# Two-layer hybrid of gated, convolutional and attention branches with output projections

A Trainium2 kernel in Tile, and a series of changes to it. Each change is traced through the code, then its result is given.

The kernel runs two layers over 2048 tokens of width 1024, passing intermediate results through DRAM tiles such as `d_x1`, `d_v2`, `d_g2` and `d_o2`. Products with the weights keep precision by splitting each operand into a float32r high part and a remainder, accumulated in PSUM banks such as those of tags `A` and `C`. The second layer's attention is cut into 24 units, two halves for each of 12 heads, whose steps (`score1`, `score2`, `maxima`, `exp1`, `exp2`, `put1`, `put2`, `sums`) are registered with `at_time` and called in sorted order. That order is the program order: the framework derives the data dependencies from it, so a read called before a write sees the old contents. Tiles of one tag share a fixed number of slots, and `P1`, `PC` and the value buffer `VB` are reused by hand from one unit or head to another.

## The inputs

The reference program's inputs, by name, type and shape:

~~~text
x: float32 [1, 2048, 1024]
ln_in_g: float32 [1024]
ln_in_b: float32 [1024]
w_in: float32 [1, 1024, 2816]
gmlp_ln_g: float32 [1, 256]
gmlp_ln_b: float32 [1, 256]
w_spatial: float32 [1, 4, 128, 128]
b_spatial: float32 [1, 4, 128]
conv_w: float32 [1, 31, 256]
conv_b: float32 [1, 256]
conv_ln_g: float32 [1, 256]
conv_ln_b: float32 [1, 256]
attn_sink: float32 [1, 8]
rel_bias: float32 [32, 8]
w_out: float32 [1, 1024, 1024]
post_ln_g: float32 [1, 1024]
post_ln_b: float32 [1, 1024]
norm_pre_g_2: float32 [1024]
w_in_2: float32 [1024, 4096]
conv_w_2: float32 [3, 256]
w_out_2: float32 [1024, 1024]
norm_post_g_2: float32 [1024]
~~~

## The kernel

This version passes the check below. Parts that the changes do not touch are left out, as marked.

~~~python
import itertools
import math
from contextlib import ExitStack
import numpy as np
import concourse.bass as bass
import concourse.tile as tile
from concourse import mybir
from concourse._compat import with_exitstack
from concourse.masks import make_identity
F = mybir.dt.float32
R = mybir.dt.float32r
I = mybir.dt.int32
AF = mybir.ActivationFunctionType
OP = mybir.AluOpType
AX = mybir.AxisListType
S = 2048
D = 1024
NEG = -1e30
ALPHA = 2.0 ** 0.25
GELU_C = math.sqrt(2.0 / math.pi)
@with_exitstack
def tile_hybrid(
    ctx: ExitStack,
    tc: tile.TileContext,
# ... lines 25 to 29 left out
):
# ... lines 31 to 35 left out
    P = ctx.enter_context(tc.tile_pool(name="sb", bufs=1))
    dram = ctx.enter_context(tc.tile_pool(name="dram", bufs=1, space=bass.MemoryType.DRAM))
    psum = ctx.enter_context(tc.tile_pool(name="psum", bufs=1, space=bass.MemoryType.PSUM))
    BANKS = {"A": 3, "B": 2, "C": 2, "D": 1}
    def bank(tag):
        return psum.tile([128, 512], F, tag=tag, name="ps" + tag, bufs=BANKS[tag])
    def big(name, ty=F):
        return P.tile([128, 4096], ty, tag="big", name=name, bufs=10)
    def t2(name, ty=F):
        return P.tile([128, 512], ty, tag="t2", name=name, bufs=7)
    def wt(tag, ty, bufs):
        return P.tile([128, 8, 128], ty, tag=tag, name=tag, bufs=bufs)
    def small(name, shape, bufs=1):
        return P.tile(shape, F, tag=name, name=name, bufs=bufs)
    def dma(dst, src):
        nc.sync.dma_start(dst, src)
    def col(ap, n, name):
        t = small(name, [128, n])
        dma(t, ap.rearrange("(e p) -> p e", p=128))
        return t
    def row(dst, ap):
        n = dst.shape[-1]
        dma(dst, bass.AP(tensor=ap.tensor, offset=ap.offset, ap=[[0, dst.shape[0]], [1, n]]))
    def sub_lo(eng, dst, src, hi):
        eng.tensor_tensor(dst, src, hi.bitcast(F), op=OP.subtract)
    def copy(dst, src, **kw):
        nc.scalar.activation(dst, src, AF.Copy, **kw)
    def transpose4(pt, src):
        for t in range(4):
            nc.tensor.transpose(pt[:, t * 128:t * 128 + 128], src(t), ident)
    ident = small("ident", [128, 128])
    make_identity(nc, ident)
    mhalf = small("mhalf", [128, 4])
    nc.vector.memset(mhalf, -0.5)
    def rsqrt(dst, v, tmp):
        n = v.shape[1]
        nc.gpsimd.tensor_tensor(dst, v, mhalf[:, :n], op=OP.pow)
        nc.vector.tensor_tensor(tmp, dst, dst, op=OP.mult)
        nc.vector.scalar_tensor_tensor(tmp, tmp, -0.5, v, op0=OP.mult, op1=OP.mult)
        nc.vector.scalar_tensor_tensor(dst, tmp, 1.5, dst, op0=OP.add, op1=OP.mult)
    def rsqrt_dve(dst, v, tmp):
        nc.vector.tensor_scalar(tmp.bitcast(I), v.bitcast(I), 1, None, op0=OP.logical_shift_right)
        nc.vector.tensor_scalar(dst.bitcast(I), tmp.bitcast(I), -1, 0x5F3759DF, op0=OP.mult, op1=OP.add)
        for _ in range(3):
            nc.vector.tensor_tensor(tmp, dst, dst, op=OP.mult)
            nc.vector.scalar_tensor_tensor(tmp, tmp, -0.5, v, op0=OP.mult, op1=OP.mult)
            nc.vector.scalar_tensor_tensor(dst, tmp, 1.5, dst, op0=OP.add, op1=OP.mult)
    def dt(name, shape):
        return dram.tile(shape, F, name=name)
    d_qhi, d_qlo = dt("d_qhi", [512, S]), dt("d_qlo", [512, S])
    d_khi, d_klo = dt("d_khi", [128, S]), dt("d_klo", [128, S])
    d_v1 = dt("d_v1", [16, 128, 256])
    d_gu = dt("d_gu", [256, S])
    d_sp, d_yb, d_bg = dt("d_sp", [256, S]), dt("d_yb", [256, S]), dt("d_bg", [256, S])
    d_cg = dt("d_cg", [512, S])
    d_x1 = dt("d_x1", [S, D])
    d_q2hi, d_q2lo = dt("d_q2hi", [768, S]), dt("d_q2lo", [768, S])
    d_k2hi, d_k2lo = dt("d_k2hi", [768, S]), dt("d_k2lo", [768, S])
    d_v2, d_v2f = dt("d_v2", [S, 12, 128]), dt("d_v2f", [S, 12, 64])
    d_g2, d_cv2, d_o2 = dt("d_g2", [768, S]), dt("d_cv2", [256, S]), dt("d_o2", [768, S])
    d_bias = dt("d_bias", [128, 4096])
    rstd_s = small("rstd_s", [128, 16])
    nmr_s = small("nmr_s", [128, 16])
    def split_weights(ap):
        raw, hi, lo = wt("wraw", F, 1), wt("whi", R, 3), wt("wlo", R, 3)
        dma(raw, ap.rearrange("(k p) c -> p k c", p=128))
        copy(hi, raw)
        sub_lo(nc.gpsimd, lo, raw, hi)
        return hi, lo
    def group(w, cols, rhs, by_chunk=False):
        n = len(cols)
        if by_chunk:
            wps = [split_weights(w[:, c0:c0 + 128]) for c0 in cols]
        for i in range(4 * n):
            c, e = divmod(i, n) if by_chunk else (i % 4, i // 4)
            if not by_chunk and c == 0:
                wp = split_weights(w[:, cols[e]:cols[e] + 128])
            hi, lo = wps[e] if by_chunk else wp
            xh, xl = rhs[c]
            ps = bank("A")
            for k in range(8):
                nc.tensor.matmul(ps, hi[:, k], xh[:, k], start=k == 0, stop=False)
                nc.tensor.matmul(ps, hi[:, k], xl[:, k], start=False, stop=False)
                nc.tensor.matmul(ps, lo[:, k], xh[:, k], start=False, stop=k == 7)
            yield c, e, slice(c * 512, c * 512 + 512), ps
    def silu2(dst, ps):
        t = t2("t")
        nc.scalar.activation(t, ps, AF.Tanh, scale=0.5)
        nc.vector.scalar_tensor_tensor(dst if dst is not None else t, t, 1.0, ps, op0=OP.add, op1=OP.mult)
        return t
    def gelu2(dst, ps):
        u = t2("u")
        nc.scalar.activation(u, ps, AF.Square)
        nc.vector.tensor_scalar(u, u, 0.044715, 1.0, op0=OP.mult, op1=OP.add)
        nc.vector.tensor_tensor(u, u, ps, op=OP.mult)
        nc.scalar.activation(u, u, AF.Tanh, scale=GELU_C)
        nc.vector.scalar_tensor_tensor(dst, u, 1.0, ps, op0=OP.add, op1=OP.mult)
    def token_norm(tag, chunk, eps, btag):
        st, mv = small(tag + "st", [128, 4, 6], 2), small(tag + "mv", [128, 4, 2], 2)
        ve, tmp, rs = small(tag + "ve", [128, 4], 2), small(tag + "vt", [128, 4], 2), small(tag + "rs", [128, 4], 2)
        pts = []
        for hf in range(2):
            pt = bank(btag)
            for t in range(2):
                for e in range(2):
# ... lines 141 to 148 left out
        def normed(dst, t):
            nc.vector.tensor_scalar(dst, pts[t // 2][:, (t % 2) * 256:(t % 2) * 256 + 256], mv[:, t, 0:1], rs[:, t:t + 1], op0=OP.subtract, op1=OP.mult)
        return normed
    XT, XC = [], []
    def load_x(c):
        xc = big("xc").rearrange("p (t d) -> p t d", t=4)
        for t in range(4):
            dma(xc[:, t], x[c * 512 + t * 128:c * 512 + t * 128 + 128])
        XC.append(xc)
# ... lines 158 to 161 left out
    def first_gates():
        for _ in range(3):
            c, e, cs, ps = next(first)
            t = silu2(None, ps)
            dma(d_bg[e * 128:e * 128 + 128, cs] if e < 2 else d_cg[0:128, cs], t)
# ... lines 167 to 198 left out
    def glu(e, cs, ps):
        t = t2("t")
        nc.scalar.activation(t, ps, AF.Tanh, scale=0.5)
        nc.vector.scalar_tensor_tensor(y2[:, e, cs], t, 1.0, y2[:, e, cs], op0=OP.add, op1=OP.mult)
# ... lines 203 to 257 left out
    def behind(units, each=1):
        for u in units:
            yield u
            for _ in range(each):
                next(conv, None)
# ... lines 263 to 286 left out
    def put_q(rows, cs, ps):
        hi, lo = t2("qh", R), t2("ql", R)
        copy(hi, ps, scale=0.125)
        nc.vector.scalar_tensor_tensor(lo, ps, 0.125, hi.bitcast(F), op0=OP.mult, op1=OP.subtract)
        dma(d_qhi[rows, cs], hi.bitcast(F))
        dma(d_qlo[rows, cs], lo.bitcast(F))
# ... lines 293 to 351 left out
    def last_gates(n):
        for _ in range(n):
            c, e, cs, ps = next(last)
            t = silu2(None, ps)
            dma(d_cg[128 + e * 128:256 + e * 128, cs], t)
# ... lines 357 to 361 left out
    def split_wout(dst, raw, w, hf):
        raw = raw.rearrange("p (k c) -> p k c", k=8)
        hi, lo = (big(q, R).rearrange("p (k c) -> p k c", k=8) for q in ("woh", "wol"))
        src = w[:, hf * 512:hf * 512 + 512].rearrange("(k p) c -> p k c", p=128)
        for j in range(4):
            js = slice(2 * j, 2 * j + 2)
            dma(raw[:, js], src[:, js])
            copy(hi[:, js], raw[:, js])
            sub_lo(nc.vector if j % 2 else nc.gpsimd, lo[:, js], raw[:, js], hi[:, js])
        dst[0].append(hi)
        dst[1].append(lo)
    def out_proj(hf, mh, ml, wo, tag):
        ps = bank(tag)
        hi, lo = wo[0][hf], wo[1][hf]
        for k in range(8):
            nc.tensor.matmul(ps, mh[:, k], hi[:, k], start=k == 0, stop=False)
            nc.tensor.matmul(ps, mh[:, k], lo[:, k], start=False, stop=False)
            nc.tensor.matmul(ps, ml[:, k], hi[:, k], start=False, stop=k == 7)
        return ps
    T = [big("arena%d" % i) for i in range(6)]
    bias = T[0][:, 0:3072].rearrange("p (h k) -> p h k", h=8)
    ag, ab, pg, pb = T[0][:, 3072:4096], T[1][:, 3072:4096], T[5][:, 2048:3072], T[5][:, 3072:4096]
    XR = [T[5][:, 0:1024], T[5][:, 1024:2048], T[2][:, 3072:4096]]
# ... lines 385 to 387 left out
    def band(b):
        k0, k1 = max(b - 1, 0), min(b + 1, 15)
        return k0, k1 - k0 + 1
    def attn_load(b):
# ... lines 392 to 394 left out
        A = T[3 + b % 2]
        Y = A[:, 0:1024].rearrange("p (h t) -> p h t", h=8)
        XX = A[:, 1024:1792].rearrange("p (v t) -> p v t", v=2)
        KL = A[:, 1792:2176]
# ... lines 399 to 406 left out
    def val_load(b):
        k0, nk = band(b)
        bsl = slice(b * 128, b * 128 + 128)
        A = T[3 + b % 2]
        V = A[:, 2176:2944].rearrange("p (t d) -> p t d", t=3)
        cg, sy = A[:, 2944:3456], A[:, 3456:3968].rearrange("p (e t) -> p e t", e=4)
        dma(V[:, :nk], d_v1[k0:k0 + nk].rearrange("t p d -> p t d"))
        dma(cg.rearrange("p (e t) -> p e t", e=4), d_cg[:, bsl].rearrange("(e p) t -> p e t", p=128))
        dma(sy[:, 0:2], d_sp[:, bsl].rearrange("(e p) t -> p e t", p=128))
        dma(sy[:, 2:4], d_yb[:, bsl].rearrange("(e p) t -> p e t", p=128))
        return V.bitcast(R), cg, sy
    def scores1(b, loaded):
        k0, nk = band(b)
        n, ko = nk * 128, (k0 - (b - 1)) * 128
        Y, XX, KL = loaded
# ... lines 422 to 432 left out
        for q in range(2):
            g = slice(4 * q, 4 * q + 4)
            nc.vector.tensor_tensor(m[:, g], m[:, g], sink[:, g], op=OP.max)
            nc.vector.tensor_tensor(es[:, g], sink[:, g], m[:, g], op=OP.subtract)
            nc.vector.tensor_scalar(m[:, g], m[:, g], -1.0, None, op0=OP.mult)
            for h in range(4 * q, 4 * q + 4):
                nc.scalar.activation(s[:, h, :n], s[:, h, :n], AF.Exp, bias=m[:, h:h + 1], accum_out=dn[:, h:h + 1])
# ... lines 440 to 445 left out
    def values1(b, s, loaded):
        k0, nk = band(b)
        V, cg, sy = loaded
        mh, ml = wt("whi", R, 3), wt("wlo", R, 3)
        mix = t2("mix")
        for kv in range(2):
            po = bank("D")
            for kt in range(nk):
                pt = bank("B")
                transpose4(pt, lambda g: s[:, 4 * kv + g, kt * 128:kt * 128 + 128])
                th, tl = t2("pTh", R), t2("pTl", R)
                copy(th, pt)
                sub_lo(nc.vector, tl, pt, th)
                vv = V[:, kt, kv * 128:kv * 128 + 128]
                nc.tensor.matmul(po, vv, th, start=kt == 0, stop=False)
                nc.tensor.matmul(po, vv, tl, start=False, stop=kt == nk - 1)
            ot = t2("ot")[0:64].rearrange("p (a b t) -> p a b t", a=2, b=2)
            p4 = po.rearrange("p (a b t) -> p a b t", a=2, b=2)
            copy(ot, p4[64:128])
            for pr in range(2):
                nc.vector.tensor_tensor(mix[pr * 64:pr * 64 + 64, kv * 256:kv * 256 + 256].rearrange("p (a t) -> p a t", a=2), p4[0:64, :, pr], ot[:, :, pr], op=OP.add)
        nc.vector.tensor_tensor(mix, mix, cg, op=OP.mult)
        for q, sc_, src in ((0, 0.25, sy), (1, 0.5, mix.rearrange("p (e t) -> p e t", e=4))):
            qs = slice(4 * q, 4 * q + 4)
            copy(mh[:, qs], src, scale=sc_)
            nc.vector.scalar_tensor_tensor(ml[:, qs], src, sc_, mh[:, qs].bitcast(F), op0=OP.mult, op1=OP.subtract)
        return mh, ml
    def output1(b, mixed):
        bsl = slice(b * 128, b * 128 + 128)
        xr = XR[b % 3]
        st, mv, sm = small("ost", [128, 2, 6], 2), small("omv", [128, 2], 2), small("osm", [128, 4], 2)
        for hf in range(2):
            ps = out_proj(hf, *mixed, wo, "C")
            hs = slice(hf * 512, hf * 512 + 512)
            nc.vector.tensor_tensor(xr[:, hs], xr[:, hs], ps, op=OP.add)
            nc.vector.bn_stats(st[:, hf], xr[:, hs])
        nc.vector.bn_aggr(mv, st.rearrange("p a b -> p (a b)"))
        nc.vector.tensor_scalar(sm[:, 0:1], mv[:, 1:2], 1e-5, None, op0=OP.add)
        rsqrt_dve(sm[:, 1:2], sm[:, 0:1], sm[:, 2:3])
        nc.vector.tensor_scalar(xr, xr, mv[:, 0:1], sm[:, 1:2], op0=OP.subtract, op1=OP.mult)
        nc.gpsimd.tensor_tensor(xr, xr, pg, op=OP.mult)
        nc.gpsimd.tensor_tensor(xr, xr, pb, op=OP.add)
        dma(d_x1[bsl], xr)
    def residual(b):
        xr = XR[b % 3]
        dma(xr, x[b * 128:b * 128 + 128])
        nc.scalar.activation(xr, xr, AF.Identity, bias=nmr_s[:, b:b + 1], scale=rstd_s[:, b:b + 1])
        nc.gpsimd.tensor_tensor(xr, xr, ag, op=OP.mult)
        nc.gpsimd.tensor_tensor(xr, xr, ab, op=OP.add)
    qk = attn_load(0)
    s_next = scores1(0, qk)
# ... lines 497 to 505 left out
    row(pb, post_ln_b[0])
    nc.vector.tensor_scalar(ag, ag, ALPHA, None, op0=OP.mult)
    nc.vector.tensor_scalar(ab, ab, ALPHA, None, op0=OP.mult)
    def r4(t):
        return t.rearrange("p (r i) -> p r i", r=4)
    def at(t, rs, w):
        return t[rs].rearrange("p (r i) -> p r i", r=4)[:, :, 128 * w:128 * w + 128]
    g2 = col(norm_pre_g_2, 8, "g2")
    HT = []
    def norm2(w):
        xc = big("xc2").rearrange("p (r d) -> p r d", r=4)
        src = d_x1[w * 512:w * 512 + 512].rearrange("(p r) d -> p r d", r=4)
        for r in range(4):
            dma(xc[:, r], src[:, r])
        hh, hl = (big(q, R).rearrange("p (k t) -> p k t", k=8) for q in ("hh", "hl"))
        ms, mq = small("ms", [128, 4], 2), small("mq", [128, 4, 2], 2)
        rs, tmp = small("hrs", [128, 4], 2), small("hvt", [128, 4], 2)
        for t in range(4):
            for q in range(2):
                nc.scalar.activation(hh[:, 2 * t + q], xc[:, t, q * 512:q * 512 + 512], AF.Square, accum_out=mq[:, t, q:q + 1])
        nc.vector.tensor_tensor(ms, mq[:, :, 0], mq[:, :, 1], op=OP.add)
        nc.vector.tensor_scalar(ms, ms, 1.0 / D, 1e-6, op0=OP.mult, op1=OP.add)
        rsqrt(rs, ms, tmp)
        for t in range(4):
            nc.vector.tensor_scalar(xc[:, t], xc[:, t], rs[:, t:t + 1], None, op0=OP.mult)
        for d in range(8):
            pt = bank("B")
# ... lines 533 to 536 left out
    def gates2(cols):
        for w, e, _, ps in group(w_in_2, cols, HT, True):
            t = silu2(None, ps)
            r0 = cols[e] - 2304
            dma(at(d_g2, slice(r0, r0 + 128), w), r4(t))
            yield
    def ahead(gen, n):
        for _ in range(n):
            next(gen)
# ... lines 546 to 573 left out
    for j in range(3):
        for c0, sc_, dhi, dlo in ((0, 0.125, d_q2hi, d_q2lo), (768, 1.0, d_k2hi, d_k2lo)):
            for w, e, ws, ps in group(w_in_2, (c0 + j * 256, c0 + j * 256 + 128), HT):
                sw, tt = rw2[:, step % 4], rw2[:, 4 + step % 4]
                step += 1
                hi, lo = t2("rhi", R), t2("rlo", R)
                for q in range(4):
                    copy(sw[(q ^ 1) * 32:(q ^ 1) * 32 + 32], ps[q * 32:q * 32 + 32])
                nc.vector.tensor_tensor(tt, ps, cs_t[:, 0, ws], op=OP.mult)
                nc.gpsimd.tensor_tensor(sw, sw, cs_t[:, 1, ws], op=OP.mult)
                nc.vector.tensor_tensor(tt, tt, sw, op=OP.add)
                copy(hi, tt, scale=sc_)
                nc.vector.scalar_tensor_tensor(lo, tt, sc_, hi.bitcast(F), op0=OP.mult, op1=OP.subtract)
                rsl = slice(j * 256 + e * 128, j * 256 + e * 128 + 128)
                dma(at(dhi, rsl, w), r4(hi).bitcast(F))
                dma(at(dlo, rsl, w), r4(lo).bitcast(F))
        for w, e, ws, ps in group(w_in_2, (1536 + j * 256, 1664 + j * 256), HT):
            vf = t2("vf")
            copy(vf, ps)
            pt = bank("B")
            transpose4(pt, lambda r: vf[:, r * 128:r * 128 + 128])
            vt = t2("vt2f")
            copy(vt, pt)
            dma(d_v2f[w * 512:w * 512 + 512, 4 * j + 2 * e:4 * j + 2 * e + 2].rearrange("(p r) h d -> p r h d", r=4), vt.rearrange("p (r h d) -> p r h d", r=4, h=2))
            for q in range(2):
                vt = t2("vt2", R)
                src = pt[:, q * 256:q * 256 + 256].rearrange("p (v d) -> p v d", v=4)
                v4 = vt.rearrange("p (v d) -> p v d", v=4)
                copy(v4[:, :, 64:128], src)
                sub_lo(nc.vector, v4[:, :, 0:64], src, v4[:, :, 64:128])
                dst = d_v2[w * 512:w * 512 + 512, 4 * j + 2 * e:4 * j + 2 * e + 2].rearrange("(p r) h d -> p r h d", r=4)[:, 2 * q:2 * q + 2]
                dma(dst, vt.rearrange("p (r h d) -> p r h d", r=2, h=2).bitcast(F))
    cw2, cw2r = small("cw2", [128, 2, 3]), t2("cw2r")[0:3, 0:256]
    dma(cw2r, conv_w_2)
    pt = bank("B")
    for e in range(2):
        nc.tensor.transpose(pt[:, e * 4:e * 4 + 3], cw2r[:, e * 128:e * 128 + 128], ident[:3, :3])
    nc.vector.tensor_copy(cw2, pt[:, 0:8].rearrange("p (e k) -> p e k", e=2)[:, :, 0:3])
    for j in range(2):
        u = big("u2").rearrange("p (k t) -> p k t", k=8)
        o = 3072 + j * 128
        for w, e, _, ps in group(w_in_2, (o, o + 512), HT):
            us = u[:, 2:6, 128 * w:128 * w + 128]
            if e == 0:
                copy(us, r4(ps))
            else:
                nc.vector.tensor_tensor(us, us, r4(ps), op=OP.mult)
        nc.vector.memset(u[:, 0:2, 0:1], 0.0)
        nc.vector.tensor_copy(u[:, 0:2, 1:512], u[:, 4:6, 0:511])
        for k in range(4):
            nc.vector.tensor_scalar(u[:, k], u[:, k], cw2[:, j, 0:1], None, op0=OP.mult)
            for i in (1, 2):
                nc.vector.scalar_tensor_tensor(u[:, k], u[:, k + i], cw2[:, j, i:i + 1], u[:, k], op0=OP.mult, op1=OP.add)
        for w, e, _, ps in group(w_in_2, (o + 256, o + 768), HT):
            ys = u[:, 0:4, 128 * w:128 * w + 128]
            if e == 0:
                nc.vector.tensor_tensor(ys, ys, r4(ps), op=OP.mult)
            else:
                t = silu2(None, ps)
                nc.vector.tensor_tensor(ys, ys, r4(t), op=OP.mult)
        dma(d_cv2[j * 128:j * 128 + 128], u[:, 0:4].rearrange("p r i -> p (r i)"))
    for _ in gates2((2688, 2816, 2944)):
        pass
    cst = wt("wraw", F, 1).rearrange("p a b -> p (a b)")
    mask1, same, dm, mask23 = cst[:, 0:256], cst[:, 256:384], cst[:, 384:388], cst[:, 512:1024]
    dma(mask1, c_mask1)
    dma(mask23, c_mask23)
    dma(cst[:, 256:388], c_same)
    YN, ZZ, VV = big("YN", R), big("ZZ", R), big("VV", R)
    VB = VV[:, 0:2048].rearrange("p (n d) -> p n d", n=16)
    split1 = VV[:, 2048:3072], VV[:, 3072:4096]
    VC = {}
    PA, PB = big("PA"), big("PB")
    P1 = [PA[:, 0:2048], PA[:, 2048:4096], PB[:, 0:2048]]
    gp2, rp2 = PB[:, 2048:3072], PB[:, 3072:4096]
    PC = [big("PC%d" % i) for i in range(3)]
    sums_t = wt("whi", F, 3).rearrange("p a b -> p (a b)")
    heads = {}
    def load_qk(h):
        hs = slice(h * 64, h * 64 + 64)
        odd = h % 2
        hr, lr = slice(odd * 64, odd * 64 + 64), slice(64 - odd * 64, 128 - odd * 64)
        YX = big("YX", R)
        Yp, Xp = YX[:, 0:2048], YX[:, 2048:4096]
        Yn, Zp = YN[:, odd * 2048:odd * 2048 + 2048], ZZ[:, (h // 2 % 2) * 2048:(h // 2 % 2) * 2048 + 2048]
        dma(Yp[hr].bitcast(F), d_q2hi[hs])
        dma(Yp[lr].bitcast(F), d_q2lo[hs])
        if not odd:
            dma(Zp.bitcast(F), d_k2lo[h * 64:h * 64 + 128])
        dma(Xp[0:64].bitcast(F), d_k2hi[hs])
        dma(Xp[64:128].bitcast(F), d_k2hi[hs])
        nc.vector.tensor_copy(Yn.rearrange("p (b r i) -> p b r i", r=4, i=32), Yp.bitcast(F).rearrange("p (r b i) -> p b r i", r=4, i=32))
        heads[h] = (Yp, Xp, Yn, Zp[hr], hr)
    def load_vc(h):
        VC[h] = wt("wlo", F, 3).rearrange("p a (b d) -> p (a b) d", b=2)
        for r in range(4):
            dma(VC[h][:, r * 4:r * 4 + 4], d_v2f[:, h].rearrange("(w p r) d -> r p w d", r=4, p=128)[r])
    def load_vb(h):
        for r in range(4):
            dma(VB[r * 32:r * 32 + 32].bitcast(F), d_v2[:, h].rearrange("(b i r) d -> r i b d", r=4, i=32)[r])
    tags = itertools.cycle('BBD')
    def exchange(dst, src):
        Z, C = small("Z", [128, 4, 2, 4], 2), small("C", [128, 4, 2, 4], 2)
        nc.vector.tensor_tensor(Z, src.unsqueeze(1).to_broadcast([128, 4, 2, 4]), dm.unsqueeze(2).unsqueeze(3).to_broadcast([128, 4, 2, 4]), op=OP.mult)
        pe = bank("D")[:, 0:32]
        nc.tensor.matmul(pe, same, Z.rearrange("p r w b -> p (r w b)"), start=True, stop=True)
        nc.vector.tensor_tensor(C, pe.rearrange("p (r w b) -> p r w b", r=4, w=2), dm.unsqueeze(1).unsqueeze(2).to_broadcast([128, 4, 2, 4]), op=OP.mult)
        nc.vector.tensor_reduce(dst, C, op=OP.add, axis=AX.X)
    class Unit:
        def __init__(self, u):
            self.u = u
            self.h, self.half = divmod(u, 2)
            self.w0 = 2 * self.half
            self.p1 = P1[u % 3].rearrange("p (b k) -> p b k", b=8)
            self.po = {}
        def pc(self, r, w):
            n0 = 128 * self.w0 + 128
            n, o = (n0, r * n0) if w == self.w0 else (n0 + 128, 4 * n0 + r * (n0 + 128))
            return PC[self.u % 3][:, o:o + n]
        def own1(self, i):
            return 0 if 8 * self.half + i else 128
        def score1(self, i):
            if i == 0:
# ... lines 697 to 699 left out
            b = 8 * self.half + i
            ps = bank("A")
            t0 = 0 if b else 1
            n = (2 - t0) * 128
            bsl = slice(b * 128, b * 128 + 128)
            ks = slice(b - 1 + t0, b + 1)
            nc.tensor.matmul(ps[:, :n], Yn[:, bsl], X4[:, ks], start=True, stop=False)
            nc.tensor.matmul(ps[:, :n], Yn[hr, bsl], Z4[:, ks], start=False, stop=True)
            nc.vector.tensor_tensor_reduce(
                out=self.p1[:, i, t0 * 128:256], in0=ps[:, :n], in1=mask1[:, t0 * 128:256], scale=1.0, scalar=-3e38,
                op0=OP.add, op1=OP.max, accum_out=self.X1[:, 0, i:i + 1])
        def score2(self, i):
            Yp, Xp, Yn, Zp, hr = heads[self.h]
            w, r = self.w0 + i // 4, i % 4
            ps = bank("A")
            n = 128 * w + 128
            qs = slice(r * 512 + w * 128, r * 512 + w * 128 + 128)
            nc.tensor.matmul(ps[:, :n], Yp[:, qs], Xp[:, r * 512:r * 512 + n], start=True, stop=False)
            nc.tensor.matmul(ps[:, :n], Yp[hr, qs], Zp[:, r * 512:r * 512 + n], start=False, stop=True)
            k = r * 2 + i // 4
            nc.vector.tensor_tensor_reduce(
                out=self.pc(r, w), in0=ps[:, :n], in1=mask23[:, 512 - n:512], scale=1.0, scalar=-3e38,
                op0=OP.add, op1=OP.max, accum_out=self.X2[:, 0, k:k + 1])
        def maxima(self):
            M, nm = small("M", [128, 8], 2), small("nm", [128, 2, 8], 3)
            self.nm = nm
            exchange(M.rearrange("p (r w) -> p r w", r=4), self.X1[:, 0].rearrange("p (w b) -> p w b", b=4))
            nc.vector.tensor_tensor(M, M, self.X2[:, 0], op=OP.max)
            nc.vector.tensor_scalar(nm[:, 1], M, -1.0, None, op0=OP.mult)
            exchange(nm[:, 0].rearrange("p (w b) -> p b w", b=4), nm[:, 1].rearrange("p (r w) -> p w r", r=4))
        def exp1(self, i):
            v = self.p1[:, i, self.own1(i):256]
            nc.scalar.activation(v, v, AF.Exp, bias=self.nm[:, 0, i:i + 1], accum_out=self.X1[:, 1, i:i + 1])
        def exp2(self, i):
            w, r = self.w0 + i // 4, i % 4
            k = r * 2 + i // 4
            v = self.pc(r, w)
            nc.scalar.activation(v, v, AF.Exp, bias=self.nm[:, 1, k:k + 1], accum_out=self.X2[:, 1, k:k + 1])
        def put1(self, w):
            wl = 4 * (w - self.w0)
            po = self.po[w] = bank("C")
            th, tl = split1 if w % 2 == 0 else (wt(q, R, 3).rearrange("p a b -> p (a b)") for q in ("whi", "wlo"))
            for j, blk in enumerate((((0, 1), (1, 0), (2, 1), (3, 0)), ((1, 1), (2, 0), (3, 1), (0, 0)))):
                if w == 0 and j:
                    blk = blk[:3]
                pt = bank(next(tags))
                for i, (b, own) in enumerate(blk):
                    nc.tensor.transpose(pt[:, i * 128:i * 128 + 128], self.p1[:, wl + b, own * 128:own * 128 + 128], ident)
                n = len(blk) * 128
                js = slice(j * 512, j * 512 + n)
                copy(th[:, js], pt[:, :n])
                sub_lo(nc.vector, tl[:, js], pt[:, :n], th[:, js])
                yield
            p4 = po.rearrange("p (r b i) -> p r b i", r=4, b=4)
            def products(kb, src, b0, nb):
                for T_ in (th, tl):
                    rhs = T_[:, src:src + nb * 128].rearrange("p (b r i) -> p r b i", b=nb, r=4)
                    nc.tensor.matmul(p4[:, :, b0:b0 + nb], VB[:, 4 * w + kb], rhs, start=kb == 0 and T_ is th, stop=False)
            products(0, 0, 0, 2)
            products(2, 256, 2, 2)
            products(1, 512, 1, 2)
            if w:
                products(-1, 896, 0, 1)
            products(3, 768, 3, 1)
            yield
        def put2(self, w):
            po = self.po[w]
            blocks = [(r, kb) for r in range(4) for kb in range(w + 1)]
            for j in range(w + 1):
                pt = bank(next(tags))
                for i, (r, kb) in enumerate(blocks[4 * j:4 * j + 4]):
                    nc.tensor.transpose(pt[:, i * 128:i * 128 + 128], self.pc(r, w)[:, kb * 128:kb * 128 + 128], ident)
                th = t2("pT")
                copy(th, pt)
                for i, (r, kb) in enumerate(blocks[4 * j:4 * j + 4]):
                    nc.tensor.matmul(po[0:64, r * 128:r * 128 + 128], VC[self.h][:, r * 4 + kb], th[:, i * 128:i * 128 + 128], start=False, stop=j == w and i == 3)
                if j == w:
                    nc.tensor.matmul(po[64:128, 0:2], ident[0:1, 64:128], ident[0:1, 0:2], start=False, stop=True)
                yield
            ot = sums_t[0:64, (w % 2) * 512:(w % 2) * 512 + 512]
            copy(ot, po[64:128])
            nc.vector.tensor_tensor(ot, po[0:64], ot, op=OP.add)
            dma(at(d_o2, slice(self.h * 64, self.h * 64 + 64), w), r4(ot))
            yield
        def sums(self):
            h, half, w0 = self.h, self.half, self.w0
            if h % 2 == 0:
                den[half] = small("den%d" % half, [128, 2, 8], 2)
            dn = den[half][:, h % 2]
            exchange(dn.rearrange("p (r w) -> p r w", r=4), self.X1[:, 1].rearrange("p (w b) -> p w b", b=4))
# ... lines 790 to 792 left out
            nc.vector.reciprocal(den[half], den[half])
            pt = bank("D")
            nc.tensor.transpose(pt[0:16, 0:128], den[half].rearrange("p h k -> p (h k)"), ident)
            rt = small("rt", [16, 128])
            copy(rt, pt[0:16, 0:128])
            d_rd = dt("d_rd%d" % self.u, [16, 128])
            dma(d_rd, rt)
            for q in range(2):
                dma(rp2[q * 64:q * 64 + 64], bass.AP(tensor=d_rd.tensor, offset=d_rd.offset + q * 1024, ap=[[0, 64], [1, 1024]]))
            es = slice((h - 1) * 64, h * 64 + 64)
            gsl = d_g2[es].rearrange("p (r i) -> p r i", r=4)[:, :, w0 * 128:w0 * 128 + 256]
            g4 = gp2.rearrange("p (r i) -> p r i", r=4)
            dma(g4, gsl)
            nc.gpsimd.tensor_tensor(gp2, gp2, rp2, op=OP.mult)
            dma(gsl, g4)
    den = {}
    events = []
    def at_time(t, f, *a):
        events.append((t, len(events), f, a))
    LAG, DEL = 0.0, 0.0
    for u in range(24):
        U = Unit(u)
        n0 = 128 * U.w0 + 128
        cols = [1024, 1024, 4 * n0, 4 * (n0 + 128)]
        tot = float(sum(cols))
        ends = np.cumsum([0] + cols) / tot
        for q in range(4):
            a, d = ends[q], (ends[q + 1] - ends[q])
            for i in range(4):
                k = (q % 2) * 4 + i
                at_time(u - 1 + a + d * i / 4, U.score1 if q < 2 else U.score2, k)
                at_time(u + DEL + a + d * i / 4, U.exp1 if q < 2 else U.exp2, k)
            w = U.w0 + q % 2
            gen = U.put1(w) if q < 2 else U.put2(w)
            n = 3 if q < 2 else w + 2
            for i in range(n):
                at_time(u + DEL + a + d + LAG + d * i / n * 0.999, next, gen, None)
        at_time(u + DEL - 0.0001, U.maxima)
        at_time(u + DEL + 1.1, U.sums)
    for h in range(12):
        at_time(2 * h - 2.5 if h else -2, load_qk, h)
        at_time(2 * h - 0.44 + LAG + DEL if h else -0.2, load_vb, h)
        at_time(2 * h + LAG + DEL + 0.365 if h else -0.4, load_vc, h)
    wo2 = [], []
    fin = {}
    def load_wout2(hf):
        split_wout(wo2, big("wor"), w_out_2, hf)
    def load_gain():
        fin["g"] = wt("wraw", F, 1).rearrange("p a b -> p (a b)")
        row(fin["g"], norm_post_g_2)
    def load_out2(w):
        xr = big("xr2").rearrange("p (r d) -> p r d", r=4)
        mx = big("mx").rearrange("p (e r t) -> p e r t", e=8, r=4)
# ... lines 846 to 857 left out
        fin[w] = xr, mx, gt
    def out2(w, r):
        xr, mx, gt = fin[w]
        gp = fin["g"]
        nc.gpsimd.tensor_tensor(mx[:, 0:6, r], mx[:, 0:6, r], gt[:, :, r], op=OP.mult)
        mh, ml = wt("whi", R, 3), wt("wlo", R, 3)
        copy(mh, mx[:, :, r], scale=0.5)
        nc.vector.scalar_tensor_tensor(ml, mx[:, :, r], 0.5, mh.bitcast(F), op0=OP.mult, op1=OP.subtract)
        sm, sv = small("fsm", [128, 2], 2), small("fsv", [128, 4], 2)
        pss = []
        for hf in range(2):
            ps = out_proj(hf, mh, ml, wo2, "AC"[hf])
            nc.scalar.activation(t2("junk"), ps, AF.Square, accum_out=sm[:, hf:hf + 1])
            pss.append(ps)
        nc.vector.tensor_tensor(sv[:, 0:1], sm[:, 0:1], sm[:, 1:2], op=OP.add)
        nc.vector.tensor_scalar(sv[:, 0:1], sv[:, 0:1], 1.0 / D, 1e-6, op0=OP.mult, op1=OP.add)
        rsqrt(sv[:, 1:2], sv[:, 0:1], sv[:, 2:3])
        for hf in range(2):
            hsl = slice(hf * 512, hf * 512 + 512)
            yo = t2("yo")
            nc.vector.scalar_tensor_tensor(yo, pss[hf], sv[:, 1:2], gp[:, hsl], op0=OP.mult, op1=OP.mult)
            nc.gpsimd.tensor_tensor(xr[:, r, hsl], xr[:, r, hsl], yo, op=OP.add)
        dma(out[w * 512:w * 512 + 512].rearrange("(p r) d -> p r d", r=4)[:, r], xr[:, r])
    at_time(22.2, load_wout2, 0)
    at_time(23.05, load_wout2, 1)
    at_time(23.4, load_gain)
    late = LAG + DEL
    at_time(23.21 + late, load_out2, 0)
    at_time(23.7 + late, load_out2, 1)
    for w in range(4):
        if w > 1:
            at_time(24.8 + late + w - 1.4, load_out2, w)
        for r in range(4):
            at_time(24.8 + late + w + 0.25 * r, out2, w, r)
    for t, _, f, a in sorted(events, key=lambda e: e[:2]):
        f(*a)
def _consts():
    f = np.float32
    w, r, p = np.meshgrid(np.arange(4), np.arange(4), np.arange(128), indexing="ij")
    t = (512 * w + 4 * p + r).reshape(-1)
    inv = (f(10000.0) ** (-np.arange(32, dtype=f) * f(2.0) / f(64))).astype(f)
    ang = (t.astype(f)[None, :] * inv[:, None]).astype(f).astype(np.float64)
    cos, sin = np.cos(ang).astype(f), np.sin(ang).astype(f)
    cos = np.concatenate([cos] * 4, 0)
    sin = np.concatenate([-sin, sin, -sin, sin], 0)
    rel = np.arange(512) - 255
    n = np.abs(rel)
    large = 8 + np.array([sum(a * a >= 64 * 2 ** k for k in range(1, 64)) for a in n])
    bucket = np.where(rel > 0, 16, 0) + np.where(n < 8, n, np.minimum(large, 15))
    hot = np.zeros((33, 512), f)
    hot[bucket, np.arange(512)] = 1.0
    hot[:, n > 128] = 0.0
    hot[32, n > 128] = 1.0
    tq = np.arange(128)[:, None]
    o, r, i = np.meshgrid(np.arange(2), np.arange(4), np.arange(32), indexing="ij")
    dist = 4 * (tq % 32) + tq // 32 - (128 * (o - 1) + 4 * i + r).reshape(1, -1)
    mask1 = np.where((dist >= 0) & (dist <= 128), 0.0, NEG).astype(f)
    dist = tq - (np.arange(512)[None, :] - 384)
    mult = ((dist >= 0) & (dist <= 128)).astype(int) + ((dist >= 0) & (dist % 4 == 0))
    mask23 = np.where(mult == 0, NEG, np.where(mult == 2, math.log(2.0), 0.0)).astype(f)
    q = np.arange(128)[:, None]
    same = q % 32 == np.arange(128)[None, :] % 32
    d = np.arange(4)[None, :] == q // 32
    same = np.concatenate([same, d], 1).astype(f)
    return {"c_cos": cos, "c_sin": sin, "c_hot": hot, "c_mask1": mask1, "c_mask23": mask23, "c_same": same}
_INS = ['x', 'ln_in_g', 'ln_in_b', 'w_in', 'gmlp_ln_g', 'gmlp_ln_b', 'w_spatial', 'b_spatial', 'conv_w', 'conv_b',
        'conv_ln_g', 'conv_ln_b', 'attn_sink', 'rel_bias', 'w_out', 'post_ln_g', 'post_ln_b', 'norm_pre_g_2',
        'w_in_2', 'conv_w_2', 'w_out_2', 'norm_post_g_2']
_CONSTS = ['c_cos', 'c_sin', 'c_hot', 'c_mask1', 'c_mask23', 'c_same']
_OUTS = [((1, 2048, 1024), 'float32')]
def _build(inputs):
    import concourse.bacc as _bacc
    import concourse.tile as _tile
    nc = _bacc.Bacc("TRN2", target_bir_lowering=False, num_devices=1)
    arrays, args = {}, []
    given = dict(inputs)
    given.update(_consts())
    for name in _INS + _CONSTS:
        a = np.ascontiguousarray(given[name])
        arrays[f"in_{name}_dram"] = a
        args.append(nc.dram_tensor(f"in_{name}_dram", a.shape, mybir.dt.from_np(a.dtype), kind="ExternalInput").ap())
    for i, (shape, dtype) in enumerate(_OUTS):
        args.append(nc.dram_tensor(f"out_{i}_dram", shape, mybir.dt.from_np(np.dtype(dtype)), kind="ExternalOutput").ap())
# ... lines 941 to 943 left out
def kernel(**inputs):
    from concourse.bass_utils import run_bass_kernel_spmd as _run
    nc, arrays = _build(inputs)
    r = _run(nc, [arrays], core_ids=[0])
    return r.results[0]["out_0_dram"]
~~~

## The check

Each version is built for the chip and then run in the instruction-level simulator with its race detector on. The run must end, and the outputs must be finite and agree with the reference within bounds. A version can fail by a data race (a PSUM bank conflict among them), a semaphore race, a deadlock, NaN or inf, wrong values, a read of memory that it has not written, or a refusal by the build. The simulator fills memory that was never written with NaN and refuses most reads of bytes that still belong to an earlier tile. Tile gives a tile its slot at its first write; tiles of one tag take their slots in the order in which the code first writes them, while other ready work may be reordered; a deadlock over slots is found when the kernel is built.

## Change 1, to the kernel above

~~~diff
--- before.py
+++ after.py
@@ -9,7 +9,6 @@
 from concourse.masks import make_identity
 F = mybir.dt.float32
 R = mybir.dt.float32r
-I = mybir.dt.int32
 AF = mybir.ActivationFunctionType
 OP = mybir.AluOpType
 AX = mybir.AxisListType
@@ -73,13 +72,6 @@
         nc.vector.tensor_tensor(tmp, dst, dst, op=OP.mult)
         nc.vector.scalar_tensor_tensor(tmp, tmp, -0.5, v, op0=OP.mult, op1=OP.mult)
         nc.vector.scalar_tensor_tensor(dst, tmp, 1.5, dst, op0=OP.add, op1=OP.mult)
-    def rsqrt_dve(dst, v, tmp):
-        nc.vector.tensor_scalar(tmp.bitcast(I), v.bitcast(I), 1, None, op0=OP.logical_shift_right)
-        nc.vector.tensor_scalar(dst.bitcast(I), tmp.bitcast(I), -1, 0x5F3759DF, op0=OP.mult, op1=OP.add)
-        for _ in range(3):
-            nc.vector.tensor_tensor(tmp, dst, dst, op=OP.mult)
-            nc.vector.scalar_tensor_tensor(tmp, tmp, -0.5, v, op0=OP.mult, op1=OP.mult)
-            nc.vector.scalar_tensor_tensor(dst, tmp, 1.5, dst, op0=OP.add, op1=OP.mult)
     def dt(name, shape):
         return dram.tile(shape, F, name=name)
     d_qhi, d_qlo = dt("d_qhi", [512, S]), dt("d_qlo", [512, S])
@@ -481,7 +473,7 @@
             nc.vector.bn_stats(st[:, hf], xr[:, hs])
         nc.vector.bn_aggr(mv, st.rearrange("p a b -> p (a b)"))
         nc.vector.tensor_scalar(sm[:, 0:1], mv[:, 1:2], 1e-5, None, op0=OP.add)
-        rsqrt_dve(sm[:, 1:2], sm[:, 0:1], sm[:, 2:3])
+        rsqrt(sm[:, 1:2], sm[:, 0:1], sm[:, 2:3])
         nc.vector.tensor_scalar(xr, xr, mv[:, 0:1], sm[:, 1:2], op0=OP.subtract, op1=OP.mult)
         nc.gpsimd.tensor_tensor(xr, xr, pg, op=OP.mult)
         nc.gpsimd.tensor_tensor(xr, xr, pb, op=OP.add)
~~~

The change deletes `rsqrt_dve` and the alias `I`, and has `output1` call `rsqrt`, which starts from a GpSimd `pow` and does one Newton step on VectorE. Two things are to be checked: whether `rsqrt` leaves an accurate result in `sm[:, 1:2]` before `xr` is normalised with it, and whether no remaining line of the kernel needs `rsqrt_dve` or `I`.

`output1` writes the variance plus 1e-5 to `sm[:, 0:1]` on VectorE and passes `sm[:, 1:2]` as `dst` and `sm[:, 2:3]` as `tmp`, three different columns. `v.shape[1]` is 1, so the GpSimd `pow` reads one column of `mhalf`, which `nc.vector.memset(mhalf, -0.5)` filled. With y the power result, `tmp` becomes y·y and then -0.5·y·y·v, and `dst` becomes (1.5 - 0.5·y·y·v)·y. For exact y the factor is 1, and a relative error e shrinks to about 1.5·e². The steps alternate between VectorE, GpSimd and VectorE on one SBUF tile, so the dependencies on `sm` put a wait at each change of engine. The `tensor_scalar` on `xr` reads the column after the last of these writes.

In the printed code `bitcast(I)` occurs four times, all in the first two statements of `rsqrt_dve`, and `output1` holds the only call of that function. The other bitcasts name `F` or `R`. `rsqrt` allocates no tile, so no slot count changes, and both places hold.

Verdict: it passes the check.

Result: the version passed the check.

## Change 2, on top of change 1

~~~diff
--- before.py
+++ after.py
@@ -9,6 +9,7 @@
 from concourse.masks import make_identity
 F = mybir.dt.float32
 R = mybir.dt.float32r
+I = mybir.dt.int32
 AF = mybir.ActivationFunctionType
 OP = mybir.AluOpType
 AX = mybir.AxisListType
@@ -801,7 +802,7 @@
     events = []
     def at_time(t, f, *a):
         events.append((t, len(events), f, a))
-    LAG, DEL = 0.0, 0.0
+    LAG, DEL = -0.2, 0.5
     for u in range(24):
         U = Unit(u)
         n0 = 128 * U.w0 + 128
~~~

The change sets `LAG, DEL` to -0.2 and 0.5, which moves the scheduled times of the second layer's attention steps after the scores, and defines an unused alias `I`. Two things are to be checked: whether `load_out2` reads `d_g2` and `d_o2` only after `sums` and `put2` have written them, and whether every block transposed in `put1` and `put2` has already passed through `exp1` or `exp2`.

`late` is now 0.3, which puts `load_out2(0)` at 23.51. Unit 22 is head 11, half 0: its `put2` steps write `d_o2` at 23.09 for `w` 0 and 23.49 for `w` 1, both earlier. Its `sums` stands at 22 + 0.5 + 1.1 = 23.6, so the gates of heads 10 and 11 are read before their division by the softmax sum. That fault gives wrong but finite numbers.

For half 0, `ends` is 0, 0.286, 0.571, 0.714, 1. `put2(0)` starts at u + 0.5 + 0.714 - 0.2 = u + 1.014, while the four `exp2` calls for `w` 0 run from u + 1.071. All four transposes take raw scores, which hold `NEG`, -1e30, for every future key, so in every row but the last. `put1(0)` starts at u + 0.586, before `exp1(3)` at u + 0.714, so block 3 carries `NEG` into the last row too.

Every query of `w` 0 then has values of order 1e30 in `d_o2`. In `out2(0, 0)` the projection into bank `A` inherits that size, and `AF.Square` overflows fp32 in every element, with the gates rescaled or not.

Verdict: it produces NaN or inf.

Result: the version produced NaN or inf.

~~~text
NonfiniteError: dt.float32@psA_18541_set:[[512, 128], [1, 512]]_acted has 65536 nonfinite elements, 100%
~~~

## Change 3, on top of change 1

~~~diff
--- before.py
+++ after.py
@@ -9,6 +9,7 @@
 from concourse.masks import make_identity
 F = mybir.dt.float32
 R = mybir.dt.float32r
+I = mybir.dt.int32
 AF = mybir.ActivationFunctionType
 OP = mybir.AluOpType
 AX = mybir.AxisListType
@@ -801,7 +802,7 @@
     events = []
     def at_time(t, f, *a):
         events.append((t, len(events), f, a))
-    LAG, DEL = 0.0, 0.0
+    LAG, DEL = 0.4, 0.2
     for u in range(24):
         U = Unit(u)
         n0 = 128 * U.w0 + 128
@@ -873,14 +874,13 @@
     at_time(22.2, load_wout2, 0)
     at_time(23.05, load_wout2, 1)
     at_time(23.4, load_gain)
-    late = LAG + DEL
-    at_time(23.21 + late, load_out2, 0)
-    at_time(23.7 + late, load_out2, 1)
+    at_time(23.41, load_out2, 0)
+    at_time(23.9, load_out2, 1)
     for w in range(4):
         if w > 1:
-            at_time(24.8 + late + w - 1.4, load_out2, w)
+            at_time(25 + w - 1.4, load_out2, w)
         for r in range(4):
-            at_time(24.8 + late + w + 0.25 * r, out2, w, r)
+            at_time(25 + w + 0.25 * r, out2, w, r)
     for t, _, f, a in sorted(events, key=lambda e: e[:2]):
         f(*a)
 def _consts():
~~~

The change sets `LAG, DEL` to 0.4 and 0.2, gives `load_out2` and `out2` fixed times in place of `late`, and defines an unused alias `I`. Two things are to be checked: whether `load_out2` comes after the `put2` and `sums` writes of the `d_o2` and `d_g2` columns it reads, and whether `put1` and `put2` finish with `P1` and `PC` before a later unit's scores overwrite them.

The last `put2` step writes `d_o2` at 23.386 and 23.790 for `w` 0 and 1 (unit 22), and at 24.441 and 24.891 for `w` 2 and 3 (unit 23). `sums` rescales `d_g2` at 22 + 0.2 + 1.1 = 23.3 and at 24.3. `load_out2` is called at 23.41, 23.9, 25.6 and 26.6. Each call follows both writes of its columns; the closest pair is 23.386 against 23.41.

A `put1` or `put2` generator starts 0.4 after the end of its quarter of exponentials, so it transposes finished values. In half 0 `put1` ends at u + 1.362 and `put2` at u + 1.790; in half 1 they end at u + 1.085 and u + 1.891. Index u % 3 returns with unit u + 3, whose `score1` starts at u + 2 and whose `score2` starts no earlier than u + 2.364. Both buffers are read out first. `load_vb(h)` at 2h + 0.16 also follows the previous head's last `put1` step at 2h + 0.085. `LAG` delays `put1` and `put2` alike, so at most two `po` tiles of tag `C` are live in code order, as many as the tag has banks. The alias `I` touches no instruction.

Verdict: it passes the check.

Result: the version passed the check.

## Change 4, to the kernel above

~~~diff
--- before.py
+++ after.py
@@ -809,7 +809,7 @@
     events = []
     def at_time(t, f, *a):
         events.append((t, len(events), f, a))
-    LAG, DEL = 0.0, 0.0
+    LAG, DEL = -0.2, 0.5
     for u in range(24):
         U = Unit(u)
         n0 = 128 * U.w0 + 128
~~~

The change sets `LAG, DEL` to -0.2 and 0.5, so the exponentials, transposes, value products, sums and final loads are emitted at other times. Two things are to be checked: whether `put1` and `put2` transpose only scores that `exp1` and `exp2` have already replaced, and whether `sums` has rescaled the columns of `d_g2` before `load_out2` reads them.

In half 0 `ends` is 0, 0.286, 0.571, 0.714, 1. The `exp1` calls for `w` 0 stand at u + 0.5, 0.571, 0.643 and 0.714, but `put1(0)` begins at u + 0.5 + 0.286 - 0.2 = u + 0.586. Its first step transposes blocks 0 to 3, so blocks 2 and 3 are still raw scores. `put2(0)` begins at u + 1.014, before its first `exp2` at u + 1.071, so its four blocks are raw in full. Raw masked entries are `NEG`, -1e30. In `put2(0)` every row but the last has a future key, and the last row lies in block 3 of `put1(0)`, which has masked keys as well.

`sums` of unit 22 stands at 23.6 and `load_out2(0)` at 23.21 + 0.3 = 23.51. The gates of heads 10 and 11 are therefore read unscaled, a second fault that leaves finite, wrong values.

The first fault shows itself in `out2(0, 0)`. All 128 rows of its input are of order 1e30, `out_proj` carries that into bank `A`, and `AF.Square` of each element exceeds the fp32 range and becomes infinite.

Verdict: it produces NaN or inf.

Result: the version produced NaN or inf.

~~~text
NonfiniteError: dt.float32@psA_18653_set:[[512, 128], [1, 512]]_acted has 65536 nonfinite elements, 100%
~~~

## Change 5, to the kernel above

~~~diff
--- before.py
+++ after.py
@@ -881,14 +881,13 @@
     at_time(22.2, load_wout2, 0)
     at_time(23.05, load_wout2, 1)
     at_time(23.4, load_gain)
-    late = LAG + DEL
-    at_time(23.21 + late, load_out2, 0)
-    at_time(23.7 + late, load_out2, 1)
+    at_time(23.41, load_out2, 0)
+    at_time(23.9, load_out2, 1)
     for w in range(4):
         if w > 1:
-            at_time(24.8 + late + w - 1.4, load_out2, w)
+            at_time(25 + w - 1.4, load_out2, w)
         for r in range(4):
-            at_time(24.8 + late + w + 0.25 * r, out2, w, r)
+            at_time(25 + w + 0.25 * r, out2, w, r)
     for t, _, f, a in sorted(events, key=lambda e: e[:2]):
         f(*a)
 def _consts():
~~~

The change replaces the `late` offset with fixed times, so `load_out2` and `out2` are emitted 0.2 later while `LAG` and `DEL` stay zero. Two things are to be checked: whether `fin["g"]`, now requested before the first `load_out2`, can wait for the `wraw` slot of `cst` without blocking the remaining work, and whether `load_out2` follows every write of the `d_o2` and `d_g2` columns it reads.

`load_gain` stands at 23.4 and `load_out2(0)` at 23.41. Tag `wraw` has one slot, held by `cst`. The last `score2` of unit 23 is at 22.91 and its `maxima` at 22.9999, so after 23.4 only `sums` of unit 23, at 24.1, still reads `same` and `dm` through `exchange`. That `exchange` needs its score tiles, `Z`, `C` and bank `D`; nothing in it waits for `fin["g"]` or for another `wraw` tile. The gain's DMA is therefore held until `cst` is released while other ready work passes it. `out2(0, 0)`, the first reader of the gain, comes at 25.0, so no circle forms.

With both offsets zero, unit 22 finishes `d_o2` at 22.786 for `w` 0 and 23.190 for `w` 1, and its `sums` runs at 23.1. Unit 23 finishes at 23.841 and 24.291, with `sums` at 24.1. The loads stand at 23.41, 23.9, 25.6 and 26.6, each later than both writes of its own columns.

Verdict: it passes the check.

Result: the version passed the check.

## Change 6, to the kernel above

~~~diff
--- before.py
+++ after.py
@@ -738,11 +738,11 @@
         def put1(self, w):
             wl = 4 * (w - self.w0)
             po = self.po[w] = bank("C")
-            th, tl = split1 if w % 2 == 0 else (wt(q, R, 3).rearrange("p a b -> p (a b)") for q in ("whi", "wlo"))
+            th, tl = (wt(q, R, 3).rearrange("p a b -> p (a b)") for q in ("whi", "wlo"))
             for j, blk in enumerate((((0, 1), (1, 0), (2, 1), (3, 0)), ((1, 1), (2, 0), (3, 1), (0, 0)))):
                 if w == 0 and j:
                     blk = blk[:3]
-                pt = bank(next(tags))
+                pt = bank("B")
                 for i, (b, own) in enumerate(blk):
                     nc.tensor.transpose(pt[:, i * 128:i * 128 + 128], self.p1[:, wl + b, own * 128:own * 128 + 128], ident)
                 n = len(blk) * 128
~~~

The change makes `put1` take `th` and `tl` from `whi` and `wlo` for every `w` instead of alternating with `split1`, and take `pt` always from bank `B`. Two things are to be checked: whether the three `whi` and three `wlo` slots suffice in code order beside `sums_t` and `VC[h]`, and whether the `B` and `D` banks can still rotate among `put1`, `put2` and `exchange`.

`put1(w)` holds `th` and `tl` over its three steps. In half 0 these stand at u + 0.286, 0.381 and 0.476, and the next `put1` starts at u + 0.571; in half 1 the first ends at u + 0.303 and the next starts at u + 0.364. So one `th` and one `tl` are live at a time in code order. Beside them `whi` carries `sums_t`, two of three slots. `wlo` carries `VC[h]`: the previous head's last read is at 2h + 0.218 and `load_vc(h)` stands at 2h + 0.365, so again two of three are live. Every tile that must be released for a new one has its last reader earlier in the code, so no slot wait closes a circle.

Each `pt` is filled, copied and subtracted within one generator step, before its `yield`. `exchange` allocates and reads its `D` bank within one call, and `put2` still draws `B`, `B`, `D` from `tags` with the same short life. Two `B` banks and one `D` bank thus always come free from earlier readers. The 1024 columns of a `wt` tile match the old `split1` halves.

Verdict: it passes the check.

Result: the version passed the check.

## Change 7, on top of change 3

~~~diff
--- before.py
+++ after.py
@@ -1,4 +1,3 @@
-import itertools
 import math
 from contextlib import ExitStack
 import numpy as np
@@ -9,7 +8,6 @@
 from concourse.masks import make_identity
 F = mybir.dt.float32
 R = mybir.dt.float32r
-I = mybir.dt.int32
 AF = mybir.ActivationFunctionType
 OP = mybir.AluOpType
 AX = mybir.AxisListType
@@ -84,7 +82,7 @@
     d_x1 = dt("d_x1", [S, D])
     d_q2hi, d_q2lo = dt("d_q2hi", [768, S]), dt("d_q2lo", [768, S])
     d_k2hi, d_k2lo = dt("d_k2hi", [768, S]), dt("d_k2lo", [768, S])
-    d_v2, d_v2f = dt("d_v2", [S, 12, 128]), dt("d_v2f", [S, 12, 64])
+    d_v2 = dt("d_v2", [S, 12, 128])
     d_g2, d_cv2, d_o2 = dt("d_g2", [768, S]), dt("d_cv2", [256, S]), dt("d_o2", [768, S])
     d_bias = dt("d_bias", [128, 4096])
     rstd_s = small("rstd_s", [128, 16])
@@ -585,9 +583,6 @@
             copy(vf, ps)
             pt = bank("B")
             transpose4(pt, lambda r: vf[:, r * 128:r * 128 + 128])
-            vt = t2("vt2f")
-            copy(vt, pt)
-            dma(d_v2f[w * 512:w * 512 + 512, 4 * j + 2 * e:4 * j + 2 * e + 2].rearrange("(p r) h d -> p r h d", r=4), vt.rearrange("p (r h d) -> p r h d", r=4, h=2))
             for q in range(2):
                 vt = t2("vt2", R)
                 src = pt[:, q * 256:q * 256 + 256].rearrange("p (v d) -> p v d", v=4)
@@ -633,9 +628,7 @@
     dma(mask23, c_mask23)
     dma(cst[:, 256:388], c_same)
     YN, ZZ, VV = big("YN", R), big("ZZ", R), big("VV", R)
-    VB = VV[:, 0:2048].rearrange("p (n d) -> p n d", n=16)
-    split1 = VV[:, 2048:3072], VV[:, 3072:4096]
-    VC = {}
+    VB, VC = (VV[:, q * 2048:q * 2048 + 2048].rearrange("p (n d) -> p n d", n=16) for q in range(2))
     PA, PB = big("PA"), big("PB")
     P1 = [PA[:, 0:2048], PA[:, 2048:4096], PB[:, 0:2048]]
     gp2, rp2 = PB[:, 2048:3072], PB[:, 3072:4096]
@@ -658,13 +651,11 @@
         nc.vector.tensor_copy(Yn.rearrange("p (b r i) -> p b r i", r=4, i=32), Yp.bitcast(F).rearrange("p (r b i) -> p b r i", r=4, i=32))
         heads[h] = (Yp, Xp, Yn, Zp[hr], hr)
     def load_vc(h):
-        VC[h] = wt("wlo", F, 3).rearrange("p a (b d) -> p (a b) d", b=2)
         for r in range(4):
-            dma(VC[h][:, r * 4:r * 4 + 4], d_v2f[:, h].rearrange("(w p r) d -> r p w d", r=4, p=128)[r])
+            dma(VC[:, r * 4:r * 4 + 4].bitcast(F), d_v2[:, h].rearrange("(w p r) d -> r p w d", r=4, p=128)[r])
     def load_vb(h):
         for r in range(4):
             dma(VB[r * 32:r * 32 + 32].bitcast(F), d_v2[:, h].rearrange("(b i r) d -> r i b d", r=4, i=32)[r])
-    tags = itertools.cycle('BBD')
     def exchange(dst, src):
         Z, C = small("Z", [128, 4, 2, 4], 2), small("C", [128, 4, 2, 4], 2)
         nc.vector.tensor_tensor(Z, src.unsqueeze(1).to_broadcast([128, 4, 2, 4]), dm.unsqueeze(2).unsqueeze(3).to_broadcast([128, 4, 2, 4]), op=OP.mult)
@@ -731,11 +722,11 @@
         def put1(self, w):
             wl = 4 * (w - self.w0)
             po = self.po[w] = bank("C")
-            th, tl = split1 if w % 2 == 0 else (wt(q, R, 3).rearrange("p a b -> p (a b)") for q in ("whi", "wlo"))
+            th, tl = (wt(q, R, 3).rearrange("p a b -> p (a b)") for q in ("whi", "wlo"))
             for j, blk in enumerate((((0, 1), (1, 0), (2, 1), (3, 0)), ((1, 1), (2, 0), (3, 1), (0, 0)))):
                 if w == 0 and j:
                     blk = blk[:3]
-                pt = bank(next(tags))
+                pt = bank("B")
                 for i, (b, own) in enumerate(blk):
                     nc.tensor.transpose(pt[:, i * 128:i * 128 + 128], self.p1[:, wl + b, own * 128:own * 128 + 128], ident)
                 n = len(blk) * 128
@@ -744,30 +735,27 @@
                 sub_lo(nc.vector, tl[:, js], pt[:, :n], th[:, js])
                 yield
             p4 = po.rearrange("p (r b i) -> p r b i", r=4, b=4)
-            def products(kb, src, b0, nb):
+            for si, (kb, src, b0, nb) in enumerate(((0, 0, 0, 2), (2, 256, 2, 2), (1, 512, 1, 2), (3, 768, 3, 1), (-1, 896, 0, 1))):
+                if 4 * w + kb < 0:
+                    continue
                 for T_ in (th, tl):
                     rhs = T_[:, src:src + nb * 128].rearrange("p (b r i) -> p r b i", b=nb, r=4)
-                    nc.tensor.matmul(p4[:, :, b0:b0 + nb], VB[:, 4 * w + kb], rhs, start=kb == 0 and T_ is th, stop=False)
-            products(0, 0, 0, 2)
-            products(2, 256, 2, 2)
-            products(1, 512, 1, 2)
-            if w:
-                products(-1, 896, 0, 1)
-            products(3, 768, 3, 1)
+                    nc.tensor.matmul(p4[:, :, b0:b0 + nb], VB[:, 4 * w + kb], rhs, start=si == 0 and T_ is th, stop=False)
             yield
         def put2(self, w):
             po = self.po[w]
             blocks = [(r, kb) for r in range(4) for kb in range(w + 1)]
             for j in range(w + 1):
-                pt = bank(next(tags))
+                pt = bank("B")
                 for i, (r, kb) in enumerate(blocks[4 * j:4 * j + 4]):
                     nc.tensor.transpose(pt[:, i * 128:i * 128 + 128], self.pc(r, w)[:, kb * 128:kb * 128 + 128], ident)
-                th = t2("pT")
+                th, tl = t2("pTh", R), t2("pTl", R)
                 copy(th, pt)
+                sub_lo(nc.vector, tl, pt, th)
                 for i, (r, kb) in enumerate(blocks[4 * j:4 * j + 4]):
-                    nc.tensor.matmul(po[0:64, r * 128:r * 128 + 128], VC[self.h][:, r * 4 + kb], th[:, i * 128:i * 128 + 128], start=False, stop=j == w and i == 3)
-                if j == w:
-                    nc.tensor.matmul(po[64:128, 0:2], ident[0:1, 64:128], ident[0:1, 0:2], start=False, stop=True)
+                    o = po[:, r * 128:r * 128 + 128]
+                    nc.tensor.matmul(o, VC[:, r * 4 + kb], th[:, i * 128:i * 128 + 128], start=False, stop=False)
+                    nc.tensor.matmul(o, VC[:, r * 4 + kb], tl[:, i * 128:i * 128 + 128], start=False, stop=j == w and i == 3)
                 yield
             ot = sums_t[0:64, (w % 2) * 512:(w % 2) * 512 + 512]
             copy(ot, po[64:128])
~~~

The change drops `d_v2f`, keeps one `VC` buffer inside `VV` loaded from `d_v2`, splits the probabilities in `put2`, reorders the `put1` products, and uses `whi`/`wlo` in every `put1` and bank `B` for all transposes of `put1` and `put2`. Two things are to be checked: whether `load_vc` overwrites `VC` only after the previous head's last `put2` read, and whether `po` accumulates every product over all 128 partitions after its single `start`.

`load_vc(h)` stands at 2h + 0.4 + 0.2 + 0.365 = 2h + 0.965. The previous head's last unit is 2h - 1; its `put2(3)` has five steps, and the fourth, the last to multiply with `VC`, is at 2h + 0.818. Head h first reads `VC` at 2h + 1.314. The single buffer is thus overwritten between its last old read and its first new one. `VB` and `VC` are separate halves of `VV`, and `[p, w, d]` rows of `d_v2` fill `VC[:, r * 4:r * 4 + 4]` exactly.

In `put1`, `si == 0` is `kb` 0, which the `continue` never skips, so each `po` gets one `start`. By the Trainium skill's page "PSUM — Partial Sum Buffer", that clears the bits of the whole bank, and later products overwrite clear columns and add to set ones. `kb` 0 writes query blocks 0 and 1, `kb` 2 writes 2 and 3, and the rest add. `VC` is now 128 wide, so every `put2` product adds on all 128 partitions, low parts in the first 64 and high parts in the last. The final addition of both halves therefore has every term.

Verdict: it passes the check.

Result: the version passed the check.
